# A change to a kernel

A Trainium2 kernel in Tile. Each change is traced through the code before it is run; then its result is given, and at the end why.

## The inputs

From the reference program:

~~~python
D_MODEL = 1024
BATCH = 1
SEQ = 2048
DEPTH = 2
N_MIXERS = 2
N_LRU = (DEPTH + 1) // 2
N_RET = DEPTH // 2
D_RNN = 3 * D_MODEL // 2
N_GATE_BLOCKS = 16
BLOCK_W = D_RNN // N_GATE_BLOCKS
CONV_W = 4
C_RG = 8.0
RET_HEADS = D_MODEL // 256
QK_HEAD = 256
V_HEAD = 2 * QK_HEAD
QK_DIM = RET_HEADS * QK_HEAD
V_DIM = RET_HEADS * V_HEAD
CHUNK = 128
ROPE_BASE = 10000.0
RMS_EPS = 1e-6
GN_EPS = 1e-5
kernel_name = "hybrid_rglru_retention_sandwich"
_drawn_inputs = setup_inputs
def setup_inputs(seed: int = 0) -> dict:
    key = jax.random.key(seed)
    ks = jax.random.split(key, 16)
    f32 = jnp.float32
    def nrm(k, shape, fan_in):
        return jax.random.normal(k, shape, f32) * (fan_in ** -0.5)
    x = jax.random.normal(ks[0], (BATCH, SEQ, D_MODEL), f32)
    norm_pre = 1.0 + 0.05 * jax.random.normal(ks[1], (DEPTH, D_MODEL), f32)
    norm_post = 1.0 + 0.05 * jax.random.normal(ks[2], (DEPTH, D_MODEL), f32)
    lru_w_in = nrm(ks[3], (N_LRU, D_MODEL, 2 * D_RNN), D_MODEL)
    lru_conv_w = nrm(ks[4], (N_LRU, CONV_W, D_RNN), CONV_W)
    lru_conv_b = 0.02 * jax.random.normal(ks[5], (N_LRU, D_RNN), f32)
    lru_w_a = nrm(ks[6], (N_LRU, N_GATE_BLOCKS, BLOCK_W, BLOCK_W), BLOCK_W)
    lru_b_a = 0.02 * jax.random.normal(ks[7], (N_LRU, D_RNN), f32)
    lru_w_x = nrm(ks[8], (N_LRU, N_GATE_BLOCKS, BLOCK_W, BLOCK_W), BLOCK_W)
    lru_b_x = 0.02 * jax.random.normal(ks[9], (N_LRU, D_RNN), f32)
    a_c = jax.random.uniform(ks[10], (N_LRU, D_RNN), f32, minval=0.9, maxval=0.999)
    sig = a_c ** (1.0 / C_RG)
    lru_lambda = jnp.log(sig) - jnp.log1p(-sig)
    lru_w_out = nrm(ks[11], (N_LRU, D_RNN, D_MODEL), D_RNN)
    ret_w_in = nrm(ks[12], (N_RET, D_MODEL, 2 * QK_DIM + 2 * V_DIM), D_MODEL)
    ret_w_out = nrm(ks[13], (N_RET, V_DIM, D_MODEL), V_DIM)
    return {"x": x, "norm_pre": norm_pre, "norm_post": norm_post,
            "lru_w_in": lru_w_in, "lru_conv_w": lru_conv_w, "lru_conv_b": lru_conv_b,
            "lru_w_a": lru_w_a, "lru_b_a": lru_b_a, "lru_w_x": lru_w_x, "lru_b_x": lru_b_x,
            "lru_lambda": lru_lambda, "lru_w_out": lru_w_out,
            "ret_w_in": ret_w_in, "ret_w_out": ret_w_out}
def setup_inputs(seed=0):
    import zlib
    import numpy as np
    out = dict(_drawn_inputs(seed))
    spreads = {}
    factors = {'lru_b_a': 8.0, 'lru_b_x': 7.764}
    for name, (base, spread) in spreads.items():
        noise = np.random.default_rng([zlib.crc32(name.encode()), seed]).standard_normal(out[name].shape)
        drawn = base * np.exp(spread * noise) if base else spread * noise
        out[name] = __import__('jax').numpy.asarray(drawn.astype(out[name].dtype))
    for name, factor in factors.items():
        out[name] = (out[name] * factor).astype(out[name].dtype)
    return out
~~~

## The kernel

This version passes the check below. Parts that the changes do not touch are left out, as marked.

~~~python
import math
from contextlib import ExitStack
import concourse.bass as bass
import concourse.tile as tile
from concourse import mybir
from concourse.masks import make_identity
F32 = mybir.dt.float32
F32R = mybir.dt.float32r
I32 = mybir.dt.int32
AF = mybir.ActivationFunctionType
ALU = mybir.AluOpType
PSUM = bass.MemoryType.PSUM
P = 128
T = 2048
D = 1024
KC = D // P
DR = 1536
NCH = DR // P
NG = 4
TB = 512
NB = T // TB
CW = 4
NH = 4
VH = 512
C = 128
BR = 256
NBR = T // BR
CPB = BR // C
RMS_EPS = 1e-6
# ... lines 30 to 32 left out
class Pool:
    def __init__(self, k, name, tags, side="left"):
        self.ctx = k.tc.tile_pool(name=name, bufs=1, side=side, reuse_waits="tile")
        self.pool = self.ctx.__enter__()
        self.k = k
        self.bufs = {t: b for t, _, _, b in tags}
        self.ready = {t: self.pool.tile(list(sh), dt, tag=t, name=k.uid(t), bufs=b) for t, sh, dt, b in tags}
    def close(self):
        self.ctx.__exit__(None, None, None)
    def tile(self, tag, shape, dt=F32):
        n = 1
        for d in shape[1:]:
            n *= d
        t = self.ready.pop(tag, None)
        if t is None or t.dtype != dt:
            t = self.pool.tile([P, n], dt, tag=tag, name=self.k.uid(tag), bufs=self.bufs[tag])
        v = t[: shape[0], :n]
        if len(shape) > 2:
            names = "abcd"[: len(shape) - 1]
# ... lines 52 to 60 stand in the diff
        self.const = ctx.enter_context(tc.tile_pool(name="const", bufs=1))
        self.wpool = Pool(self, "wpool", (("pad", (P, 24), F32, 1), ("wraw", (P, 1024), F32, 2), ("w", (P, 1024), F32R, 16)))
        self.weights, self.wraw = list(weights), []
        self.ident = self.const.tile([P, P], F32, tag="ident", name="ident")
        make_identity(nc, self.ident)
        self.ones = self.const.tile([P, P], F32, tag="ones", name="ones")
        nc.vector.memset(self.ones, 1.0)
    def uid(self, s):
        self.n += 1
        return f"{s}_{self.n}"
    def pe(self, ins):
        if self.lastpe is not None:
            self.tc.add_manual_dep(ins.ins, self.lastpe.name,
                                   mybir.DependencyInfo(mybir.DependencyClass.NoSync, mybir.DependencyReason.DATA),
                                   reason="order")
        self.lastpe = ins.ins
    def mm(self, out, lhsT, rhs, start, stop):
        self.pe(self.nc.tensor.matmul(out, lhsT, rhs, start=start, stop=stop))
    def transpose(self, out, src):
        self.pe(self.nc.tensor.transpose(out, src, self.ident))
    def load(self, dst, src):
        self.tc.keep_in_program_order(self.nc.sync.dma_start(dst, src))
    def tiny(self, s, n=1, bufs=4):
        return self.const.tile([P, n], F32, tag=f"{s}{n}", name=self.uid(s), bufs=bufs)
    def bank(self, shape, s="ps"):
        n = 1
        for d in shape[1:]:
            n *= d
        t = self.ps.tile([P, 512], F32, tag="ps", name=self.uid(s))
        v = t[: shape[0], :n]
        if len(shape) == 3:
            v = v.rearrange("p (a b) -> p a b", b=shape[2])
        return v
    def kept(self, ins, keep=True):
        if keep:
            self.tc.keep_in_program_order(ins)
    def split(self, hi, lo, raw, keep=False):
        self.kept(self.nc.scalar.activation(hi, raw, AF.Copy), keep)
        self.kept(self.nc.vector.tensor_tensor(lo, raw, hi.bitcast(F32), ALU.subtract), keep)
    def fetch(self, n, pool=None, tag="wraw"):
        while len(self.wraw) < n and self.weights:
            raw = (pool or self.wpool).tile(tag, (P, 1024))
            self.load(raw, self.weights.pop(0))
            self.wraw.append(raw)
    def weight(self, pool=None, tag="w", shape=(P, 1024), keep=True, ahead=2, tiles=None):
        self.fetch(1)
        pool = pool or self.wpool
        hi, lo = tiles or [pool.tile(tag, (P, 1024), F32R) for _ in range(2)]
        self.split(hi, lo, self.wraw.pop(0), keep)
        self.fetch(ahead)
# ... lines 111 to 118 stand in the diff
        for k in range(3):
            if n == 1:
                v.scalar_tensor_tensor(t, y, y, zh, ALU.mult, ALU.mult)
            else:
                v.tensor_tensor(t, y, y, ALU.mult)
                v.tensor_tensor(t, t, zh, ALU.mult)
            v.scalar_tensor_tensor(out if k == 2 else y, t, 1.5, y, ALU.add, ALU.mult)
    def decay_coeffs(self, lam, scratch):
        nc = self.nc
        buf = scratch.tile("c", (P, TB))
        tl = {}
        def t(s, dt=F32):
            tl[s] = buf[:, len(tl) * 16 : len(tl) * 16 + NCH]
            return tl[s] if dt == F32 else tl[s].bitcast(dt)
        ts, tt, stt = nc.vector.tensor_scalar, nc.vector.tensor_tensor, nc.vector.scalar_tensor_tensor
        z, n, r, p = t("z"), t("n"), t("r"), t("p")
# ... lines 135 to 137 left out
        ts(n, z, 1.4426950408889634, magic, ALU.mult, ALU.add)
        ts(n, n, magic, None, ALU.subtract)
        ln2hi = 0.693359375
        ln2lo = math.log(2.0) - ln2hi
        stt(r, n, ln2hi, z, ALU.mult, ALU.subtract)
        stt(r, n, ln2lo, r, ALU.mult, ALU.add)
        ts(p, r, 1.0 / 40320.0, None, ALU.mult)
        for c in (5040.0, 720.0, 120.0, 24.0, 6.0, 2.0, 1.0):
            stt(p, p, 1.0 / c, r, ALU.add, ALU.mult)
        ts(p, p, 1.0, None, ALU.add)
        w = t("w", I32)
        ts(w, n, -8388608.0, 127.0 * 8388608.0, ALU.mult, ALU.add)
        e = t("e")
        tt(e, p, w.bitcast(F32), ALU.mult)
        d = t("d")
        ts(d, e, 2.0, None, ALU.add)
        nc.vector.reciprocal(d, d)
        s, q = t("s"), t("q")
        tt(s, e, d, ALU.mult)
        tt(q, s, s, ALU.mult)
        u = t("u")
        ts(u, q, 1.0 / 19.0, None, ALU.mult)
        for c in (17.0, 15.0, 13.0, 11.0, 9.0, 7.0, 5.0, 3.0):
            stt(u, u, 1.0 / c, q, ALU.add, ALU.mult)
        stt(u, u, 1.0, s, ALU.add, ALU.mult)
        m = t("m")
        ts(m, lam, -1.0, 0.0, ALU.mult, ALU.max)
        stt(u, u, 2.0, m, ALU.mult, ALU.add)
        kt = self.const.tile([P, NCH], F32, tag="kt", name="kt")
        ke = self.const.tile([P, NCH], F32, tag="ke", name="ke")
        ts(kt, u, 4.0, None, ALU.mult)
        ts(ke, u, -8.0, None, ALU.mult)
        return kt, ke
    def small(self, src, s, queue=None):
        t = self.const.tile(list(src.shape), F32, tag=s, name="c_" + s)
# ... lines 173 to 179 stand in the diff
                                           ("u", (P, TB + CW - 1), F32, 3)))
        px = self.px = Pool(self, "p1x", (("xp", (P, 4 * TB), F32R, 4), ("xr", (P, 1024), F32, 2), ("pad", (P, 24), F32, 1)), "right")
        self.halo, self.last = [None] * 3, [None] * 3
        steps = [(g, b) for g in range(NG) for b in range(NB)]
        self.xsrc = [xT[b, j] for b in range(NB) for j in range(4)]
        self.xraw, self.xnext = [], [(g, b, j) for g, b in steps for j in range(4)]
        self.xs = [[self.tc.dram_tile([P, 4 * TB], F32, name=f"xs_{b}_{j}") for j in range(4)] for b in range(NB)]
        self.gain = self.small(gain, "gain0")
        cw, cb, lam, ba, bx = (self.small(a, t, nc.gpsimd) for a, t in
                               ((conv_w, "cw"), (conv_b, "cb"), (lam, "lam"), (b_a, "ba"), (b_x, "bx")))
        def gates(g):
# ... lines 191 to 219 stand in the diff
            us = self.rglru_u(b, mm, sc[b])
# ... lines 221 to 279 stand in the diff
        if g > 0:
            self.load(both.bitcast(F32), self.xs[b][j])
            return hi, lo
        self.fetch_x(1)
        raw = self.xraw.pop(0)
# ... lines 285 to 311 stand in the diff
        out = [self.bank([P, TB], "mm") for _ in tiles]
        order = [(k, i) for k in range(KC) for i in range(3)]
# ... lines 314 to 338 stand in the diff
        order = [(k, i) for i in range(2) for k in ks] if halves else [(k, i) for k in ks for i in range(2)]
        for k, i in order:
            for n, (a, c) in enumerate(PASSES):
                self.mm(o[i], piece(k, c), w[k][a][:, 512 * i : 512 * i + 512],
                        start=(k == 0 and n == 0), stop=(k == K - 1 and n == 2))
    def post_norm(self, res, o, gpost, xres, dst, keep=False):
        nc = self.nc
        sq = self.tiny("psq", 2, 2)
        for i in range(2):
            self.kept(nc.scalar.activation(res[:, 512 * i : 512 * i + 512], o[i], AF.Square, accum_out=sq[:, i : i + 1]), keep)
        z, rs = self.tiny("pz"), self.tiny("prs")
        self.kept(nc.vector.tensor_tensor(z, sq[:, 0:1], sq[:, 1:2], ALU.add), keep)
        nc.vector.tensor_scalar(z, z, 1.0 / D, RMS_EPS, ALU.mult, ALU.add)
        self.rsqrt(rs, z)
        for i in range(2):
            sl = slice(512 * i, 512 * i + 512)
            nc.vector.scalar_tensor_tensor(res[:, sl], o[i], rs, gpost[:, sl], ALU.mult, ALU.mult)
            nc.vector.tensor_tensor(res[:, sl], res[:, sl], xres[:, sl], ALU.add)
        nc.gpsimd.dma_start(dst, res)
    def last_norm(self, res, junk, o, gpost, xres, dst):
        nc = self.nc
        sq = self.tiny("psq", 2, 2)
        halves = [slice(0, 512), slice(512, 1024)]
        for i, sl in enumerate(halves):
            nc.scalar.activation(junk[:, sl], o[i], AF.Square, accum_out=sq[:, i : i + 1])
            nc.vector.tensor_tensor(res[:, sl], o[i], gpost[:, sl], ALU.mult)
        z, rs = self.tiny("pz"), self.tiny("prs")
        nc.vector.tensor_tensor(z, sq[:, 0:1], sq[:, 1:2], ALU.add)
        nc.vector.tensor_scalar(z, z, 1.0 / D, RMS_EPS, ALU.mult, ALU.add)
        self.rsqrt(rs, z)
        for sl, queue in zip(halves, (nc.sync, nc.scalar)):
            nc.vector.scalar_tensor_tensor(res[:, sl], res[:, sl], rs, xres[:, sl], ALU.mult, ALU.add)
            queue.dma_start(dst[:, sl], res[:, sl])
    def rows(self, t, src):
        self.load(t, src.partition_broadcast(P))
        return t
    def fetch_y(self, n):
        while len(self.yraw) < n and self.ysrc:
            src, c, t = self.ysrc.pop(0)
# ... lines 378 to 387 stand in the diff
        nc = self.nc
        pending, o, done = [], {}, {}
        def piece(t):
            pcs, s = self.pcs[t // 2], t % 2
            return lambda k, c: pcs[k // 4][c][:, k % 4, s * P : s * P + P]
        def upto(t, k):
            if t not in o:
                o[t] = [self.bank([P, 512], "o") for _ in range(2)]
            self.product(o[t], w, piece(t), range(done.get(t, 0), k), NCH)
# ... lines 397 to 405 stand in the diff
        upto(3, 4)
        self.p1.close()
        m = self.common = Pool(self, "common", tuple((f"m{i}", (P, 1024), F32, n) for i, n in enumerate((2, 2, 2, 2, 1, 3))))
        pw = Pool(self, "p2w", (("pad", (P, 1024), F32, 1), ("w2", (P, 1024), F32R, 8)))
        gpost, gpre = self.rows(m.tile("m4", (P, D)), gpost), self.rows(m.tile("m5", (P, D)), gpre)
        w2 = [pw.tile("w2", (P, 1024), F32R) for _ in range(8)]
        w += [self.weight(keep=False, tiles=w2[i : i + 2]) for i in (0, 2, 4, 6)]
        for q in range(NBR):
            for s in range(2):
                t, t0 = 2 * q + s, q * 256 + s * P
                xr = m.tile("m0", (P, D))
                self.load(xr, x[t0 : t0 + P, :])
                upto(t, NCH)
                if q + 1 == NBR and s == 1:
                    pw.close()
                    self.py.close()
                    then = self.retention_start(h1T, *begin)
                for _ in range((0, 0, 1, 1, 2)[t] if t < 5 else 1):
                    self.to_channels(*pending.pop(0), keep=t + 1 == 2 * NBR)
                if t == 13:
                    self.fetch(4, m, "m5")
                if s == 1:
                    if q == 0:
                        self.pcs[1] += [self.y_piece() for _ in range(2)]
                    elif q + 1 < NBR:
                        self.pcs.append([self.y_piece() for _ in range(3)])
                if t + 1 == 2 * NBR:
                    then[1].w += [self.first_weight(i) for i in range(4, 6)]
                res = m.tile("m1", (P, D))
                self.post_norm(res, o.pop(t), gpost, xr, x1[q][s], t + 1 == 2 * NBR)
                h = m.tile("m2", (P, D))
                sq, z, rs = self.tiny("nsq"), self.tiny("nz"), self.tiny("nrs")
                nc.scalar.activation(h, res, AF.Square, accum_out=sq)
                nc.vector.tensor_scalar(z, sq, 1.0 / D, RMS_EPS, ALU.mult, ALU.add)
                self.rsqrt(rs, z)
                nc.vector.scalar_tensor_tensor(h, res, rs, gpre, ALU.mult, ALU.mult)
                pending.append((h, h1T[q][:, :, s * P : s * P + P]))
        return then, pending[0]
    def to_channels(self, h, dst, keep=False):
        ht = self.common.tile("m3", (P, KC, P))
        for i in range(2):
# ... lines 447 to 450 left out
            self.kept(self.nc.scalar.activation(ht[:, 4 * i : 4 * i + 4, :], tp, AF.Copy), keep)
        self.nc.gpsimd.dma_start(dst, ht)
    def head_weight(self, i, ahead=2):
        args = () if i < 8 else (self.p3, "w3")
        return self.weight(*args, shape=(P, 2, 512) if i >= 4 else (P, KC, P), ahead=ahead)
    def first_weight(self, i):
        w = self.head_weight(i, 2 if i > 7 else 0)
        if i < 6:
            self.fetch(4, *((self.common, "m5") if i in (2, 3) else ()))
        return w
    def retention_start(self, h1T, cos, sin, mask, dec):
        self.p3 = Pool(self, "p3", (("hp", (P, 2 * BR), F32R, 8), ("w3", (P, 1024), F32R, 8)))
        self.p3r = Pool(self, "p3r", (("rotB", (P, 2 * BR), F32, 1), ("rotA", (P, 2 * BR), F32, 2),
                                      ("qp", (P, 1024), F32R, 2), ("kp", (P, 2 * BR), F32R, 4), ("mask", (P, C), F32, 1),
                                      ("cos", (P, BR), F32, 2), ("sin", (P, BR), F32, 2), ("hr", (P, 1024), F32, 2), ("pad", (P, 24), F32, 1)), "right")
# ... lines 466 to 468 left out
        blk.load()
        blk.w += [self.first_weight(i) for i in range(3)]
        blk.split(True)
        blk.w.append(self.first_weight(3))
        self.dec = self.small(dec, "dec")
        return block, blk
    def retention(self, then, pending, y1):
# ... lines 476 to 478 left out
        for h in range(NH):
            for q in range(NBR):
                end, final = q == NBR - 1, h == NH - 1
                nxt, nblk = [], None
                last = end and final
                for n, _ in enumerate(blk.project()):
                    for _ in range((1, 2, 1, 1, 1, 1, 1, 2, 0, 0)[n] if last else 1):
# ... lines 486 to 489 left out
                    if end and not final and n >= 2:
                        nxt.append(self.head_weight(n - 2))
                    if q == 0 and h > 0 and 2 <= n < 6:
                        w.append(self.head_weight(6 + n))
                    if n == 4 and not last:
                        nblk = block(h + end, 0 if end else q + 1, nxt if end else w)
                        nblk.load()
                    if last:
                        if n == 2:
                            raw = [self.p3r.tile("hr", (P, 8, P)) for _ in range(2)]
                            self.out1_load(y1, 0, raw)
                        if n == 4:
                            ybuf = [self.wpool.tile("w", (P, 8, P), F32R) for _ in range(4)]
                            self.split(ybuf[0], ybuf[1], raw[0])
                        if n == 5:
                            self.split(ybuf[2], ybuf[3], raw[1])
                        nxt += [self.weight() for _ in range((0, 0, 0, 0, 0, 0, 2, 1, 2, 1)[n])]
                        if n == 7:
                            work = blk.attend(y1)
                        if n >= 7:
                            for _ in range((1, 3, 1)[n - 7]):
                                next(work)
                if nblk:
                    nblk.split()
                    for _ in work:
# ... lines 515 to 517 left out
                if end:
                    w = nxt
        self.work, self.ybuf = work, ybuf
        return w
    def out1_load(self, y1, t, raw):
        q, s = divmod(t, 2)
        for m in range(2):
            self.load(raw[m], y1[q][:, s, 8 * m : 8 * m + 8, :])
    def out1(self, w, y1, gpost, x1, out):
        self.p3.close()
        m, n = self.common, T // P
        left = Pool(self, "p4", (("yr", (P, 1024), F32, 2), ("w4", (P, 1024), F32R, 10)))
        o = [self.bank([P, 512], "o") for _ in range(2)]
        def weights(c0, c1, pool=left, tag="w4"):
            for c in range(c0, c1):
                w.append(self.weight(pool, tag, ahead=0))
                self.fetch(4, *((left, "yr") if c in (8, 9) else ()))
# ... lines 535 to 538 left out
        self.fetch(4, left, "yr")
# ... lines 540 to 545 left out
        for _ in self.work:
            pass
        self.p3r.close()
        right = Pool(self, "p4r", (("yp", (P, 1024), F32R, 4), ("w5", (P, 1024), F32R, 4), ("pad", (P, 24), F32, 1)), "right")
# ... lines 550 to 554 left out
        weights(14, 16, right, "w5")
        gpost = self.rows(m.tile("m4", (P, D)), gpost)
        first(11, 16)
        ybuf = [self.ybuf, [right.tile("yp", (P, 8, P), F32R) for _ in range(4)]]
        for t in range(n):
            if t > 0:
                o = [self.bank([P, 512], "o") for _ in range(2)]
                self.product(o, w, piece(ybuf[t % 2]), range(16), 16, t == n - 1)
            if t + 1 < n:
                raw = [left.tile("yr", (P, 8, P)) if t else m.tile("m0", (P, 8, P)) for _ in range(2)]
                self.out1_load(y1, t + 1, raw)
                buf = ybuf[(t + 1) % 2]
                for i in range(2):
                    self.split(buf[2 * i], buf[2 * i + 1], raw[i])
            xr = m.tile("m0", (P, D))
            self.load(xr, x1[t // 2][t % 2])
            dst = out[t * P : t * P + P, :]
            if t + 1 < n:
                self.post_norm(m.tile("m1", (P, D)), o, gpost, xr, dst)
            else:
                self.last_norm(m.tile("m1", (P, D)), m.tile("m1", (P, D)), o, gpost, xr, dst)
        right.close()
        left.close()
        m.close()
class Tail:
    def __init__(self, k, g, b, gw, ba, bx, kt, ke, y0):
        self.k, self.nc, self.pool, self.g, self.b, self.gw = k, k.nc, k.p1, g, b, gw
        self.ba, self.bx, self.kt, self.ke, self.y0 = ba, bx, kt, ke, y0
# ... lines 583 to 649 stand in the diff
        self.k, self.nc, self.h, self.q, self.w = k, k.nc, h, q, w
        self.h1T, self.cos, self.sin, self.mask = h1T, cos, sin, mask
    def first(self, c):
        return self.q == 0 and c == 0
    def last(self, c):
        return self.q == NBR - 1 and c == CPB - 1
    def load(self):
        k, pr = self.k, self.k.p3r
        self.raw = []
        for m in range(2):
            raw = pr.tile("hr", (P, 4, BR))
            k.load(raw, self.h1T[self.q][:, 4 * m : 4 * m + 4, :])
            self.raw.append(raw)
        self.cs, self.sn = pr.tile("cos", (P, BR)), pr.tile("sin", (P, BR))
        k.load(self.cs, self.cos[self.q])
        k.load(self.sn, self.sin[self.q])
    def split(self, keep=False):
        self.hp = []
        for i in range(4):
            hi, lo = [self.k.p3.tile("hp", (P, 2, BR), F32R) for _ in range(2)]
            self.k.split(hi, lo, self.raw[i // 2][:, 2 * (i % 2) : 2 * (i % 2) + 2], keep)
            self.hp.append((hi, lo))
    def chan_major(self, t, bank, i):
        for k in range(KC):
            for n, (a, c) in enumerate(PASSES):
                self.k.mm(bank[:, i, :], self.w[t][a][:, k, :], self.hp[k // 2][c][:, k % 2, :],
                          start=(i == 0 and k == 0 and n == 0), stop=(i == 1 and k == KC - 1 and n == 2))
    def token_major(self, t, bank, c, ks):
        for k in ks:
            for n, (a, e) in enumerate(PASSES):
                self.k.mm(bank, self.hp[k // 2][a][:, k % 2, c * C : c * C + C], self.w[t + k // 2][e][:, k % 2, :],
                          start=(k == 0 and n == 0), stop=(k == KC - 1 and n == 2))
    def rotary(self, bank):
        nc = self.nc
        A, B = self.k.p3r.tile("rotA", (P, 2, BR)), self.k.p3r.tile("rotB", (P, 2, BR))
        cb = self.cs.unsqueeze(1).broadcast_to([P, 2, BR])
        sb = self.sn.unsqueeze(1).broadcast_to([P, 2, BR])
        nc.vector.tensor_tensor(A, bank, cb, ALU.mult)
        nc.vector.tensor_tensor(B, bank, sb, ALU.mult)
        nc.vector.tensor_tensor(A[:, 0], A[:, 0], B[:, 1], ALU.subtract)
        nc.vector.tensor_tensor(A[:, 1], A[:, 1], B[:, 0], ALU.add)
        return A
    def project(self):
        nc, k, p3, m = self.nc, self.k, self.k.p3r, self.k.common
        if self.q == 0:
            k.mk = p3.tile("mask", (P, C))
            k.load(k.mk, self.mask[self.h])
# ... lines 697 to 699 left out
        yield
# ... lines 701 to 704 left out
        for d in range(2):
            k.split(self.qp[:, d, :, 0, :], self.qp[:, d, :, 1, :], Qv[:, d])
        yield
        bk = k.bank([P, 2, BR], "k")
        self.chan_major(2, bk, 0)
        yield
        self.chan_major(3, bk, 1)
        self.K = self.rotary(bk)
        self.kp = [p3.tile("kp", (P, 2, BR), F32R) for _ in range(2)]
        k.split(self.kp[0], self.kp[1], self.K)
        yield
        self.vps = []
        for c in range(CPB):
            bv = k.bank([P, VH], "v")
            self.token_major(4, bv, c, range(KC))
            vp = m.tile("m0", (P, 2, VH), F32R)
            k.split(vp[:, 0], vp[:, 1], bv)
            self.vps.append(vp)
            yield
        self.sg = m.tile("m1", (P, CPB, VH))
        for c in range(CPB):
            bg = k.bank([P, VH], "g")
            self.token_major(8, bg, c, range(4))
            yield
            self.token_major(8, bg, c, range(4, KC))
            nc.scalar.activation(self.sg[:, c], bg, AF.Silu)
            yield
    def scores(self, c):
        nc, k = self.nc, self.k
        tok = slice(c * C, c * C + C)
        bs = k.bank([P, 2, C], "s")
        for n, (d, a) in enumerate(((0, 0), (0, 1), (1, 0), (1, 1))):
            k.mm(bs, self.kp[a][:, d, tok], self.qp[:, d, c, :, :], start=(n == 0), stop=(n == 3))
        if not self.last(c):
            bt = k.bank([P, 2, C], "kt")
# ... lines 740 to 745 left out
        nc.vector.tensor_tensor(S2, bs, self.mk.unsqueeze(1).broadcast_to([P, 2, C]), ALU.mult)
# ... lines 747 to 753 left out
    def output(self, c):
        nc, k, vp = self.nc, self.k, self.vps[c]
# ... lines 756 to 781 left out
        st, mv, z, rs, nb = (k.tiny(s, n, 2) for s, n in (("bst", 6), ("mv", 2), ("gz", 1), ("grs", 1), ("nb", 1)))
# ... lines 783 to 794 left out
        by = k.bank([P, 4, C], "y")
# ... lines 796 to 818 left out
def build(nc, tc, a):
    with ExitStack() as ctx:
# ... lines 821 to 823 left out
        y0 = [tc.dram_tile([NCH, P, TB], F32, name=f"y0_{b}") for b in range(NB)]
# ... lines 825 to 827 left out
        w, tail = k.rglru(a["x"], a["xT"], a["gain0"], a["conv_w"], a["conv_b"], a["gate_w"],
# ... lines 829 to 834 left out
def layout(np, x, norm_pre, norm_post, lru_w_in, lru_conv_w, lru_conv_b, lru_w_a, lru_b_a,
# ... lines 836 to 848 left out
    gw = np.stack([lru_w_a[0].reshape(NG, 4, 96, 96), lru_w_x[0].reshape(NG, 4, 96, 96)], 1)
# ... lines 850 to 859 left out
    for h in range(NH):
        tiles = []
# ... lines 862 to 894 left out
~~~

## The check

Each version is built for the chip and then run in the instruction-level simulator with its race detector on. The run must end, and the outputs must be finite and agree with the reference within bounds. A version can fail by a data race, a semaphore race, a deadlock, NaN or inf, wrong values, a read of memory that it has not written, or a refusal by the build. The simulator fills memory that was never written with NaN and refuses most reads of bytes that still belong to an earlier tile. Tile gives a tile its slot at its first write; tiles of one tag take their slots in the order in which the code first writes them, while other ready work may be reordered; a deadlock over slots is found when the kernel is built. The race detector takes semaphore waits and drains, with what follows from them, as order. Queue order serves between TensorE's matmuls and transposes, except in the row-tile case below; on another engine it does not order a compute instruction's write after an earlier compute instruction's read, whatever the distance. It also counts as data races, when nothing orders them, two engines on one PSUM bank and 32-partition quadrant, reads included; two matmuls from different row tiles of one tiling mode into one bank and quadrant; and two Pool instructions in which different Q7 cores both read or both write the same 16 partitions, the cores being counted from each operand's start partition. A wait on an engine's compute instruction covers its earlier compute instructions. Most reads of SBUF or PSUM bytes last written under another tensor's name are refused, padding included.

## Change 1, to the kernel above

~~~diff
--- before.py
+++ after.py
@@ -52,9 +52,20 @@
             v = v.rearrange("p (%s) -> p %s" % (" ".join(names), " ".join(names)),
                             **{c: d for c, d in zip(names[1:], shape[2:])})
         return v
+class Ordered:
+    def __init__(self, engine, tc):
+        self.engine, self.tc = engine, tc
+    def __getattr__(self, name):
+        f = getattr(self.engine, name)
+        def call(*a, **kw):
+            ins = f(*a, **kw)
+            self.tc.keep_in_program_order(ins)
+            return ins
+        return call
 class Kernel:
     def __init__(self, nc, tc, ctx, weights):
         self.nc, self.tc, self.ctx = nc, tc, ctx
+        self.va, self.aa = Ordered(nc.vector, tc), Ordered(nc.scalar, tc)
         self.n = 0
         self.lastpe = None
         self.ps = ctx.enter_context(tc.tile_pool(name="ps", bufs=8, space=PSUM))
@@ -111,8 +122,8 @@
         if len(shape) == 3:
             hi, lo = [t.rearrange("p (k c) -> p k c", c=shape[2]) for t in (hi, lo)]
         return hi, lo
-    def rsqrt(self, out, z, n=1):
-        v = self.nc.vector
+    def rsqrt(self, out, z, n=1, v=None):
+        v = v or self.nc.vector
         y, t, zh = self.tiny("rsy", n), self.tiny("rst", n), self.tiny("rsz", n)
         v.tensor_scalar(y.bitcast(I32), z.bitcast(I32), -0.5, 1597463007.0, ALU.mult, ALU.add)
         v.tensor_scalar(zh, z, -0.5, None, ALU.mult)
@@ -173,7 +184,7 @@
         queue.dma_start(t, src) if queue else self.load(t, src)
         return t
     def rglru(self, x, xT, gain, conv_w, conv_b, gate_w, b_a, b_x, lam, y0):
-        nc = self.nc
+        nc, aa = self.nc, self.aa
         pool = self.p1 = Pool(self, "p1", (("c", (P, TB), F32, 18), ("ri", (P, 2 * TB), F32, 4),
                                            ("c2", (P, 2 * TB), F32R, 4),
                                            ("gw", (96, 768), F32R, 2), ("dg", (P, P), F32, 2), ("sc", (P, TB), F32, NB),
@@ -191,29 +202,30 @@
             raw = pool.tile("ri", (96, 8, 96))
             self.load(raw, gate_w[g])
             gw = [pool.tile("gw", (96, 8, 96), F32R) for _ in range(2)]
-            self.split(gw[0], gw[1], raw)
+            self.split(gw[0], gw[1], raw, True)
             return gw
-        w, xp = [], []
+        w, xp, spill = [], [], []
         for i in range(6):
             spare = (pool, "ri") if i in (2, 3) else ()
             self.fetch(1, *spare)
             if i < 4:
                 self.fetch_x(1, *spare)
-            w.append(self.weight(shape=(P, KC, P), keep=False, ahead=0))
+            w.append(self.weight(shape=(P, KC, P), keep=True, ahead=0))
             if i < 4:
-                xp.append(self.x_piece(0))
-        stats = [self.row_stats(x, 0, "c2")]
+                xp.append(self.x_piece(0, spill))
+        stats = [self.row_stats(x, 0, [(pool, "c2")] * 4)]
         gw = gates(0)
-        stats.append(self.row_stats(x, 1, "ri"))
+        self.fetch_x(2)
+        for dst, src in spill:
+            self.load(dst, src)
+        rows1 = [(self.wpool, "wraw")] * 4
         kt, ke = self.decay_coeffs(lam, pool)
         sc = [pool.tile("sc", (P, TB)) for _ in range(NB)]
-        self.fetch_x(2)
         early, tail = [], None
         for n, (g, b) in enumerate(steps):
             final = n + 1 == len(steps)
-            def rows(*bs):
-                for i in bs:
-                    nc.scalar.activation(sc[i], self.row_scale(stats[i]), AF.Copy)
+            def rows(i):
+                aa.activation(sc[i], self.row_scale(*stats[i]), AF.Copy)
             mm = self.rglru_gemm(w[:3], xp, n == 0, (lambda: rows(1)) if n == 1 else None)
             if n == 0:
                 mg = self.rglru_gemm(w[3:], xp, False, lambda: rows(0))
@@ -221,59 +233,82 @@
             if tail:
                 tail.products()
             if n > 0:
-                mg = self.rglru_gemm(w[3:], xp, False, (lambda: rows(2, 3)) if n == 1 else None)
-            if final:
-                px.close()
-                self.py = Pool(self, "p2y", (("yp", (P, 1024), F32R, 8), ("yr", (P, 1024), F32, 2), ("pad", (P, 24), F32, 1)), "right")
-                self.yraw = []
-                self.ysrc = [(y0[b], 4 * m, o) for b in range(NB) for o in (0, 256) for m in range(3)]
+                mg = self.rglru_gemm(w[3:], xp, False, (lambda: (rows(2), rows(3))) if n == 1 else None)
             nxt = Tail(self, g, b, gw, ba, bx, kt, ke, y0)
             if final:
                 break
             new = []
-            for j in range(3):
-                nxt.conv(j, us[j], cw, cb)
+            if b == 1:
+                self.fetch(2)
+            if n == 0:
+                new += [self.x_piece(2) for _ in range(2)]
+                stats.append(self.row_stats(x, 1, rows1))
+                nxt.conv(0, us[0], cw, cb)
                 new.append(self.x_piece(2))
-            if b == 2:
-                early = [self.weight() for _ in range(2)]
-            if b == 3:
-                early += [self.weight() for _ in range(3)]
-            if tail:
+                nxt.conv(1, us[1], cw, cb)
+                new.append(self.x_piece(2))
+                nxt.conv(2, us[2], cw, cb)
+                nxt.gate(mg, sc[b])
+                nxt.pieces()
+                nxt.silu()
+                both = self.row_stats(x, 2, [(pool, "ri")] * 4 + [(self.wpool, "wraw")] * 4)
+                stats += [both, (both[0], 4)]
+            else:
+                for j in range(3):
+                    nxt.conv(j, us[j], cw, cb)
+                nxt.pieces()
+                if b == 1:
+                    early = [self.weight() for _ in range(2)]
+                if b == 3:
+                    early += [self.weight() for _ in range(2)]
                 tail.tanh()
-            new.append(self.x_piece(2))
-            nxt.gate(mg, sc[b])
-            nxt.silu()
-            if tail:
                 tail.exp()
-                tail.finish()
+                if b == 3:
+                    early.append(self.weight())
+                tail.decay()
+                new.append(self.x_piece(2))
+                tail.sqrt()
+                for j in range(3):
+                    tail.scan(j)
+                    new.append(self.x_piece(2))
+                if b == 3:
+                    early.append(self.weight())
+                nxt.gate(mg, sc[b])
+                nxt.silu()
             tail, xp = nxt, new
             if b == 3:
-                early.append(self.weight())
                 w = [[t.rearrange("p (k c) -> p k c", c=P) for t in e] for e in early]
-            if n == 0:
-                stats += [self.row_stats(x, i, "ri") for i in (2, 3)]
             if b == 0 and n > 0:
                 gw = tail.gw = gates(g)
+        px.close()
+        self.py = Pool(self, "p2y", (("yp", (P, 1024), F32R, 8), ("yr", (P, 1024), F32, 2), ("pad", (P, 24), F32, 1)), "right")
+        self.yraw = []
+        self.ysrc = [(y0[b], 4 * m, o) for b in range(NB) for o in (0, 256) for m in range(3)]
         self.fetch_y(2)
         for j in range(3):
             nxt.conv(j, us[j], cw, cb)
+        nxt.pieces()
+        early += [self.weight() for _ in range(2)]
         tail.tanh()
-        early += [self.weight() for _ in range(2)]
         tail.exp()
-        tail.finish()
-        self.pcs = [[self.y_piece() for _ in range(2)]]
+        self.pcs = [[self.y_piece(True)]]
         early += [self.weight()]
+        tail.decay()
+        tail.sqrt()
+        self.pcs[0].append(self.y_piece(True))
+        for j in range(3):
+            tail.scan(j)
         nxt.products()
+        early += [self.weight() for _ in range(3)]
         nxt.gate(mg, sc[b])
-        self.pcs[0].append(self.y_piece())
-        early += [self.weight() for _ in range(3)]
+        self.pcs[0].append(self.y_piece(True))
         return early, nxt
     def fetch_x(self, n, pool=None, tag="xr"):
         while len(self.xraw) < n and self.xsrc:
             raw = (pool or self.px).tile(tag, (P, 2, TB))
             self.load(raw, self.xsrc.pop(0))
             self.xraw.append(raw)
-    def x_piece(self, ahead):
+    def x_piece(self, ahead, later=None):
         g, b, j = self.xnext.pop(0)
         both = self.px.tile("xp", (P, 4 * TB), F32R)
         hi, lo = [both[:, 2 * TB * i : 2 * TB * i + 2 * TB].rearrange("p (c t) -> p c t", t=TB) for i in range(2)]
@@ -285,27 +320,32 @@
         for c in range(2):
             k = 2 * j + c
             gk = self.gain[:, k : k + 1]
-            self.nc.scalar.activation(hi[:, c], raw[:, c], AF.Copy, scale=gk)
-            self.nc.vector.scalar_tensor_tensor(lo[:, c], raw[:, c], gk, hi[:, c].bitcast(F32), ALU.mult, ALU.subtract)
-        self.nc.gpsimd.dma_start(self.xs[b][j], both.bitcast(F32))
+            self.aa.activation(hi[:, c], raw[:, c], AF.Copy, scale=gk)
+        for c in range(2):
+            k = 2 * j + c
+            gk = self.gain[:, k : k + 1]
+            self.va.scalar_tensor_tensor(lo[:, c], raw[:, c], gk, hi[:, c].bitcast(F32), ALU.mult, ALU.subtract)
+        if later is None:
+            self.nc.gpsimd.dma_start(self.xs[b][j], both.bitcast(F32))
+        else:
+            later.append((self.xs[b][j], both.bitcast(F32)))
         self.fetch_x(ahead)
         return hi, lo
-    def row_stats(self, x, b, tag):
-        nc, n = self.nc, TB // P
+    def row_stats(self, x, b, homes):
+        n = len(homes)
         sq, z, rs = self.tiny("sq", n), self.tiny("z", n), self.tiny("rs", n)
-        for i in range(n):
-            xn = self.p1.tile(tag, (P, D))
+        for i, (pool, tag) in enumerate(homes):
+            xn = pool.tile(tag, (P, D))
             self.load(xn, x[b * TB + i * P : b * TB + (i + 1) * P, :])
-            nc.scalar.activation(xn, xn, AF.Square, accum_out=sq[:, i : i + 1])
-        nc.vector.tensor_scalar(z, sq, 1.0 / D, RMS_EPS, ALU.mult, ALU.add)
-        self.rsqrt(rs, z, n)
-        return rs
-    def row_scale(self, rs):
-        nc = self.nc
+            self.aa.activation(xn, xn, AF.Square, accum_out=sq[:, i : i + 1])
+        self.va.tensor_scalar(z, sq, 1.0 / D, RMS_EPS, ALU.mult, ALU.add)
+        self.rsqrt(rs, z, n, self.va)
+        return rs, 0
+    def row_scale(self, rs, at):
         rbc = self.bank([P, TB], "rbc")
         for i in range(TB // P):
             dg = self.p1.tile("dg", (P, P))
-            nc.vector.tensor_scalar(dg, self.ident, rs[:, i : i + 1], None, ALU.mult)
+            self.va.tensor_scalar(dg, self.ident, rs[:, at + i : at + i + 1], None, ALU.mult)
             self.mm(rbc[:, i * P : (i + 1) * P], self.ones, dg, start=True, stop=True)
         return rbc
     def rglru_gemm(self, tiles, xp, arrival=False, between=None):
@@ -314,25 +354,25 @@
         if arrival:
             order.sort(key=lambda e: max(e[0] // 2, e[1]))
         for m, (k, i) in enumerate(order):
-            if m == 15 and between:
+            if m == 19 and between:
                 between()
             for n, (a, c) in enumerate(PASSES):
                 self.mm(out[i], tiles[i][a][:, k, :], xp[k // 2][c][:, k % 2, :],
                         start=(k == 0 and n == 0), stop=(k == KC - 1 and n == 2))
         return out
     def rglru_u(self, b, mm, scale):
-        nc = self.nc
+        v = self.va
         us = []
         for j in range(3):
             u = self.p1.tile("u", (P, TB + CW - 1))
-            nc.vector.tensor_tensor(u[:, CW - 1 :], mm[j], scale, ALU.mult)
+            v.tensor_tensor(u[:, CW - 1 :], mm[j], scale, ALU.mult)
             if b == 0:
-                nc.vector.memset(u[:, : CW - 1], 0.0)
+                v.memset(u[:, : CW - 1], 0.0)
             else:
-                nc.vector.tensor_copy(u[:, : CW - 1], self.halo[j])
+                v.tensor_copy(u[:, : CW - 1], self.halo[j])
             if b < NB - 1:
                 self.halo[j] = self.tiny("halo", CW - 1, 6)
-                nc.vector.tensor_copy(self.halo[j], u[:, TB:])
+                v.tensor_copy(self.halo[j], u[:, TB:])
             us.append(u)
         return us
     def product(self, o, w, piece, ks, K, halves=False):
@@ -378,10 +418,10 @@
             raw = self.py.tile("yr", (P, 4, 256))
             self.load(raw, src[c : c + 4, :, t : t + 256].rearrange("k p t -> p k t"))
             self.yraw.append(raw)
-    def y_piece(self):
+    def y_piece(self, keep=False):
         self.fetch_y(2)
         hi, lo = [self.py.tile("yp", (P, 4, 256), F32R) for _ in range(2)]
-        self.split(hi, lo, self.yraw.pop(0))
+        self.split(hi, lo, self.yraw.pop(0), keep)
         self.fetch_y(2)
         return hi, lo
     def out0(self, w, tail, y0, gpost, gpre, x, x1, h1T, begin):
@@ -397,9 +437,12 @@
             done[t] = k
         tail.tanh()
         tail.exp()
+        tail.decay()
+        tail.sqrt()
         tail.silu()
-        self.pcs.append([self.y_piece()])
-        tail.finish()
+        self.pcs.append([self.y_piece(True)])
+        for j in range(3):
+            tail.scan(j)
         upto(0, 8)
         upto(1, 8)
         upto(2, 4)
@@ -583,67 +626,73 @@
         self.xc, self.xcp = [], []
         self.xd = self.pool.tile("c2", (96, 2, TB), F32R)
     def conv(self, j, u, cw, cb):
-        nc, pool = self.nc, self.pool
-        ch = 3 * self.g + j
-        v = pool.tile("c", (P, TB))
-        nc.vector.tensor_scalar(v, u[:, :TB], cw[:, ch, 0:1], cb[:, ch : ch + 1], ALU.mult, ALU.add)
+        k, ch = self.k, 3 * self.g + j
+        v = self.pool.tile("c", (P, TB))
+        k.va.tensor_scalar(v, u[:, :TB], cw[:, ch, 0:1], cb[:, ch : ch + 1], ALU.mult, ALU.add)
         for t in range(1, CW):
-            nc.vector.scalar_tensor_tensor(v, u[:, t : t + TB], cw[:, ch, t : t + 1], v, ALU.mult, ALU.add)
-        vp = pool.tile("c2", (P, 2, TB), F32R)
-        self.k.split(vp[:, 0], vp[:, 1], v)
-        nc.gpsimd.dma_start(self.xd[32 * j : 32 * j + 32].bitcast(F32), vp[96:128].bitcast(F32))
+            k.va.scalar_tensor_tensor(v, u[:, t : t + TB], cw[:, ch, t : t + 1], v, ALU.mult, ALU.add)
         self.xc.append(v)
-        self.xcp.append(vp)
+    def pieces(self):
+        k = self.k
+        for j in range(3):
+            vp = self.pool.tile("c2", (P, 2, TB), F32R)
+            k.split(vp[:, 0], vp[:, 1], self.xc[j], True)
+            self.nc.gpsimd.dma_start(self.xd[32 * j : 32 * j + 32].bitcast(F32), vp[96:128].bitcast(F32))
+            self.xcp.append(vp)
     def products(self):
         nc, pool, k = self.nc, self.pool, self.k
         ri = self.ri = [pool.tile("ri", (P, 2, TB)) for _ in range(3)]
         rd = pool.tile("ri", (96, 2, TB))
         banks = [k.bank([96, TB], "gt") for _ in range(4)]
-        for j in range(4):
+        for i, j in enumerate((3, 0, 1, 2)):
             src = self.xd if j == 3 else self.xcp[j][:96]
             dst = rd if j == 3 else ri[j][:96]
             for e, bias in ((0, self.ba), (1, self.bx)):
-                o = banks[(2 * j + e) % 4]
+                o = banks[(2 * i + e) % 4]
                 for n, (a, c) in enumerate(PASSES):
                     k.mm(o, self.gw[a][:, 4 * e + j, :], src[:, c, :], start=(n == 0), stop=(n == 2))
-                self.k.tc.keep_in_program_order(nc.scalar.activation(dst[:, e, :], o, AF.Sigmoid, bias=bias[:, 4 * self.g + j : 4 * self.g + j + 1]))
-        for j in range(3):
-            nc.scalar.dma_start(ri[j][96:128], rd[32 * j : 32 * j + 32])
+                k.aa.activation(dst[:, e, :], o, AF.Sigmoid, bias=bias[:, 4 * self.g + j : 4 * self.g + j + 1])
+            if j == 3:
+                for m in range(3):
+                    nc.sync.dma_start(ri[m][96:128], rd[32 * m : 32 * m + 32])
     def gate(self, mg, scale):
         self.sg = [self.pool.tile("c", (P, TB)) for _ in range(3)]
         for j in range(3):
-            self.nc.vector.tensor_tensor(self.sg[j], mg[j], scale, ALU.mult)
+            self.k.va.tensor_tensor(self.sg[j], mg[j], scale, ALU.mult)
     def silu(self):
         for j in range(3):
-            self.k.tc.keep_in_program_order(self.nc.scalar.activation(self.sg[j], self.sg[j], AF.Silu))
+            self.k.aa.activation(self.sg[j], self.sg[j], AF.Silu)
     def tanh(self):
         self.tt = [self.pool.tile("c", (P, TB)) for _ in range(3)]
         for j in range(3):
             ch = 3 * self.g + j
-            self.k.tc.keep_in_program_order(self.nc.scalar.activation(self.tt[j], self.ri[j][:, 0, :], AF.Tanh, scale=self.kt[:, ch : ch + 1]))
+            self.k.aa.activation(self.tt[j], self.ri[j][:, 0, :], AF.Tanh, scale=self.kt[:, ch : ch + 1])
     def exp(self):
-        nc = self.nc
         self.ee = [self.pool.tile("c", (P, TB)) for _ in range(3)]
         for j in range(3):
             ch = 3 * self.g + j
-            self.k.tc.keep_in_program_order(nc.scalar.activation(self.ee[j], self.ri[j][:, 0, :], AF.Exp, scale=self.ke[:, ch : ch + 1]))
-        for j in range(3):
-            self.k.tc.keep_in_program_order(nc.scalar.activation(self.ri[j][:, 0, :], self.tt[j], AF.Sqrt))
-    def finish(self):
+            self.k.aa.activation(self.ee[j], self.ri[j][:, 0, :], AF.Exp, scale=self.ke[:, ch : ch + 1])
+    def decay(self):
+        for j in range(3):
+            h, e = self.tt[j], self.ee[j]
+            i = self.ri[j][:, 1, :]
+            self.nc.gpsimd.tensor_tensor(i, i, self.xc[j], ALU.mult)
+            self.k.va.scalar_tensor_tensor(e, e, 1.0, h, ALU.add, ALU.mult)
+            self.k.va.tensor_scalar(e, e, -1.0, 1.0, ALU.mult, ALU.add)
+    def sqrt(self):
+        for j in range(3):
+            self.k.aa.activation(self.ri[j][:, 0, :], self.tt[j], AF.Sqrt)
+    def scan(self, j):
         nc, k, b = self.nc, self.k, self.b
-        for j in range(3):
-            s, i, h, e, sg = self.ri[j][:, 0, :], self.ri[j][:, 1, :], self.tt[j], self.ee[j], self.sg[j]
-            nc.gpsimd.tensor_tensor(i, i, self.xc[j], ALU.mult)
-            nc.vector.scalar_tensor_tensor(e, e, 1.0, h, ALU.add, ALU.mult)
-            nc.vector.tensor_scalar(e, e, -1.0, 1.0, ALU.mult, ALU.add)
-            nc.vector.scalar_tensor_tensor(s, e, 1.0, s, ALU.add, ALU.mult)
-            nc.vector.tensor_tensor(s, s, i, ALU.mult)
-            nc.vector.tensor_tensor_scan(h, e, s, 0.0 if b == 0 else k.last[j], ALU.mult, ALU.add)
-            if b < NB - 1:
-                k.last[j] = k.tiny("last", 1, 6)
-                nc.vector.tensor_copy(k.last[j], h[:, TB - 1 : TB])
-            nc.gpsimd.tensor_tensor(sg, h, sg, ALU.mult)
-            nc.gpsimd.dma_start(self.y0[b][3 * self.g + j], sg)
+        s, i, h, e, sg = self.ri[j][:, 0, :], self.ri[j][:, 1, :], self.tt[j], self.ee[j], self.sg[j]
+        k.va.scalar_tensor_tensor(s, e, 1.0, s, ALU.add, ALU.mult)
+        k.va.tensor_tensor(s, s, i, ALU.mult)
+        k.va.tensor_tensor_scan(h, e, s, 0.0 if b == 0 else k.last[j], ALU.mult, ALU.add)
+        if b < NB - 1:
+            k.last[j] = k.tiny("last", 1, 6)
+            k.va.tensor_copy(k.last[j], h[:, TB - 1 : TB])
+        nc.gpsimd.tensor_tensor(sg, h, sg, ALU.mult)
+        nc.gpsimd.dma_start(self.y0[b][3 * self.g + j], sg)
 class Block:
     state = statep = None
     def __init__(self, k, h, q, w, h1T, cos, sin, mask):
~~~

### Trace

1. The hunks, in order.
   - `Ordered` wraps an engine and keeps every instruction in program order; `self.va` and `self.aa` are added.
   - `rsqrt` takes an engine argument `v`.
   - `rglru` setup: kept splits, `spill` for the four first pieces, `row_stats` homes (c2, wraw), and `fetch_x(2)` moved up.
   - Main loop: `rows` handles one index, the n = 0 branch is separate, the tail is split into `decay`, `sqrt` and `scan`, weights are spread differently, and `px.close()` goes after the loop.
   - `x_piece`, `row_stats` and `row_scale(rs, at)` change; `between` fires at m == 19; `rglru_u` is on `va`; `y_piece(keep)` is added; `out0` follows the new tail methods.
   - `Tail`: `pieces` is split from `conv`, `products` runs in order 3, 0, 1, 2 with copies on `nc.sync`, and `finish` is divided.

2. `Ordered`. `self.engine` and `self.tc` are instance attributes, so `__getattr__` runs only for instruction names. `v = v or self.nc.vector` tests truth through the type, which has no `__bool__`, so an `Ordered` is true. Each call returns the instruction. Kept order can only lock if, taken in program order, some tile needs a slot freed later. That makes per-tag liveness the central question.

3. Tag `wraw`, 2 slots. Each of the six setup weights does `fetch(1)` and pops with `ahead=0`, so the list is empty at n = 0. `row_stats(x, 1, rows1)` cycles four tiles, each finished by its in-place Square. `row_stats(x, 2, ...)` takes four `ri` and four `wraw` in the same way. `self.fetch(2)` comes first at b == 1, n = 1, after all of them. Later in `rglru` each `weight` pops one before refilling to 2, so slots are never short there.

4. Tag `w`, 16 slots. The current six weights hold 12 tiles. At b == 1 two early weights add 4, giving 16. At b == 3 both gemms precede the new splits, so 12 are free; `early` grows by 2 + 1 + 1 to six. For g = 3 the loop breaks with two early weights, then 2 + 1 + 3 make eight, or 16 tiles, while the old 12 are done. The old count was also eight.

5. Tags `xp` (4) and `xr` (2). n = 0 makes 2 + 1 + 1 pieces and other trips 1 + 3, so four each. The old four are last read by both gemms (and by the spill or gpsimd copy), all earlier in code. Does g = 1 read an unwritten `xs[0][j]`? The spill loop `for dst, src in spill: self.load(dst, src)` writes all four before step 0, and g = 1 loads them from step n = 3's body onward. No. The prefetch holds at most two pending `xr`.

6. Tag `c`, 18 slots. The steady trip has tail `xc` and `sg` (6), new `xc` (9), `tt` (12), `ee` (15), and `gate` asks for 3 only after the scans, which last read the tail's tiles. The final sequence is the same, with `nxt.gate` last. `decay_coeffs` has finished with its one tile. 18 suffices.

7. Tags `c2`, `ri`, `u`, `gw`. `pieces` first-writes vp0, xd, vp1, vp2: four of four, after `tail.products()` read the previous four. `products` first-writes rd, then ri0 to ri2 by copy; the old tail's `ri` were consumed by the previous trip's scans. `gates(g)` takes one `ri` after the scans and before the next products, and the two `gw` after the old group's last products. `u` is three, consumed by `conv`. The F32 request on c2 merely drops an unwritten ready tile.

8. Row scales. The homes list has eight entries, so `x[b * TB + i * P ...]` with b = 2 covers rows 1024 to 2047. `(both[0], 4)` reads columns 4 to 7 for block 3. `rows(0)` runs at n = 0 before `us`; `rows(1)` inside n = 1's first gemm, after `stats[1]`; `rows(2)` and `rows(3)` in n = 1's second gemm. Every `sc[b]` is written before it is read.

9. PSUM, eight banks. At m == 19 all three outputs have been started (k = 6, i = 1). n = 0 holds 3 + 3 + 1 = 7. n = 1 holds 3 + 1, then four `gt` banks, and `mg` follows once `rglru_u` has read `mm`. In the final part three `mg` and four `gt` make 7. In `products`, `(2 * i + e) % 4` gives 0, 1, 2, 3, 0, 1, 2, 3, each bank with one tile name, so reuse is a tracked dependency. `rbc` takes four separate 128-column matmuls, each with start. The Trainium skill's PSUM page says such a start clears bits and not data, and nothing accumulates here.

10. Tail arithmetic. The old code did sqrt into `s`, then e = (e+1)h, e = 1 − e, s = (e+1)s. `decay` forms e from `tt`, and `sqrt` then reads the still-unchanged `tt` into `ri[:, 0]`, whose last reader was `exp`. `scan` overwrites `tt` afterwards. Does that write race the ScalarE read? `scan` first reads `s`, which that Sqrt wrote, so the wait on it covers the read. The Pool product reads `xc` after `conv` and writes only `ri[:, 1]`, with both operands starting at partition 0. `last[j]` advances once per b, and b == 0 uses 0.0.

11. The copies in `products` go from rd to `ri[m][96:128]`, after both Sigmoids on rd; ScalarE fills rows 0 to 95. All 128 rows are written before `tanh`. DMA on the sync queue is legal for a plain copy.

12. `px.close()` now follows the last trip's gemms; `py` then reuses that space. `fetch_y` reads `y0[0]`, whose chunks of g = 3 were stored by the tail scanned in n = 13. `pcs[0]` gets three pieces and `pcs[1]` one: 8 `yp` tiles of 8. `silu` comes before the scans in `out0`.

13. Space. New tiny tags of width 8 are sq, z, rs, rsy, rst, rsz: 6 × 4 × 32 = 768 bytes. The fullest phase is wpool 73824 + common 49152 + p3 49152 + p3r 35424 = 207552, leaving about 5250 of about 208 KiB (224 KiB less the 16 KiB scratch the Trainium skill's SBUF page gives). Const: ident and ones 1024; width-4 tinies 768; width-8 768; halo and last 384; post-norm and width-1 rsqrt 704; nsq, nz, nrs 384; group-norm tinies 320; small inputs with kt, ke and a small `dec` about 640. That is about 4992. It fits by some 250 bytes, though `dec`'s shape and some lines are left out. Phase 1 is 91232 + 73824 + 41056 = 206112 and is looser.

14. Weighing. Every tag fits in program order, every moved read has an earlier writer, and the arithmetic is the same. The riskiest access is `scan` overwriting `tt` after the split-off Sqrt; the line `k.va.scalar_tensor_tensor(s, e, 1.0, s, ...)` closes it by waiting on that Sqrt. Remaining doubts are const space and unseen lines. The forecast is a pass.

Verdict before the run: it passes the check (chance of passing: 85 in 100).

### Result

The version passed the check.

## Why change 1 passed

A near version deadlocked:

~~~text
DeadlockException: Deadlock detected!
Tile xr_69_470 (needed by I-471, InstDMACopy from kernel.py::93) is waiting for a slot of tag 'xr' of pool 'p1x' (bufs=2); all of that tag's slots are held by xr_47_242, xr_48_244.
Tile xp_68_464 (needed by I-465, InstActivation from kernel.py::61) is waiting for a slot of tag 'xp' of pool 'p1x' (bufs=4); all of that tag's slots are held by xp_11_117, xp_19_165, xp_23_177, xp_28_190.
If the tiles on a line above must be live at the same time, raise bufs= for their tag or give some of them another tag.
  line 945, in kernel: with tile.TileContext(nc, schedule_with_timeline_sim=True) as tc:
~~~

From that version to this one:

~~~diff
--- before.py
+++ after.py
@@ -217,5 +217,7 @@
         gw = gates(0)
         self.fetch_x(2)
-        rows1 = self.row_tiles(x, 1, [(self.wpool, "wraw")] * 4)
+        for dst, src in spill:
+            self.load(dst, src)
+        rows1 = [(self.wpool, "wraw")] * 4
         kt, ke = self.decay_coeffs(lam, pool)
         sc = [pool.tile("sc", (P, TB)) for _ in range(NB)]
@@ -241,6 +243,4 @@
             if n == 0:
                 new += [self.x_piece(2) for _ in range(2)]
-                for dst, src in spill:
-                    self.load(dst, src)
                 stats.append(self.row_stats(x, 1, rows1))
                 nxt.conv(0, us[0], cw, cb)
@@ -332,15 +332,10 @@
         self.fetch_x(ahead)
         return hi, lo
-    def row_tiles(self, x, b, homes):
-        tiles = []
+    def row_stats(self, x, b, homes):
+        n = len(homes)
+        sq, z, rs = self.tiny("sq", n), self.tiny("z", n), self.tiny("rs", n)
         for i, (pool, tag) in enumerate(homes):
             xn = pool.tile(tag, (P, D))
             self.load(xn, x[b * TB + i * P : b * TB + (i + 1) * P, :])
-            tiles.append(xn)
-            yield xn
-    def row_stats(self, x, b, homes):
-        n = len(homes) if isinstance(homes, list) else TB // P
-        sq, z, rs = self.tiny("sq", n), self.tiny("z", n), self.tiny("rs", n)
-        for i, xn in enumerate(self.row_tiles(x, b, homes) if isinstance(homes, list) else homes):
             self.aa.activation(xn, xn, AF.Square, accum_out=sq[:, i : i + 1])
         self.va.tensor_scalar(z, sq, 1.0 / D, RMS_EPS, ALU.mult, ALU.add)
~~~

The tightest place is the hand-over of `xp`, four slots. Step 0's body asks for new pieces, and the first four hold all the slots until the gemms and their DRAM copies in `spill` have read them. Those copies are `self.load`, kept in program order with the other sync loads, so their place in the code decides.

Here `for dst, src in spill: self.load(dst, src)` stands after setup's `self.fetch_x(2)`, before any new `x_piece(2)`. Each copy needs only a finished piece, so the `xp` slots come free after the copies and the gemms.

The near version issued them after two `x_piece(2)` calls. The message shows the ring. I-465, the activation writing `xp_68_464`, needs an `xp` slot; all four belong to `xp_11_117`, `xp_19_165`, `xp_23_177`, `xp_28_190`, unread by `spill`. The kept order puts those copies behind I-471, the prefetch load ending an `x_piece`. I-471 needs an `xr` slot, held by `xr_47_242` and `xr_48_244`, which new pieces starting with I-465 must read. The slots come from the message; the kept-order edge is read from the code.

The rule is in the code: a kept load that frees a slot must precede any kept load whose own slot depends on that release. The `row_tiles` generator is lazy, so its loads stay inside `row_stats`, and removing it is inert.

On a chip. No chip run of this version is shown, and a pass in the simulator leaves that open.

The trace in hindsight. Step 5 decided it: the old four are read by the gemms and "by the spill or gpsimd copy", "all earlier in code". It did not say that the spill copies share a kept queue with the `xr` prefetch, which is the edge the near version closed into a ring; step 14 named the `tt` overwrite as riskiest instead. The totals recount: 207552 leaves about 5250, const about 5000 with each tile padded to 32 bytes, phase 1 206112. Step 13 guessed a small `dec`; the pass settles that the space fits, along with the doubt over unseen lines for this check.

To carry over. When stores that release a tag's slots are deferred onto a kept-order queue, check that they are issued before any load on that queue whose own slot depends on that release.
